# A change to a kernel

A Trainium2 kernel in raw Bass. Each change is traced through the code before it is run; then its result is given, and at the end why.

## The inputs

From the reference program:

~~~python
D_MODEL = 1024
BATCH = 1
SEQ = 256
DEPTH = 2
CTX_LEN = 256
GRID_W = 64
HEAD_DIM = 64
SSM_WIDTH = 512
SSM_GROUP = 16
SSM_GROUPS = SSM_WIDTH // SSM_GROUP
SSM_STATE = 64
DT_MIN = 0.001
DT_MAX = 0.1
GQA_HEADS = 8
GQA_KV_HEADS = 2
GQA_WIDTH = GQA_HEADS * HEAD_DIM
GQA_KV_WIDTH = GQA_KV_HEADS * HEAD_DIM
NA_HEADS = 8
NA_WIDTH = NA_HEADS * HEAD_DIM
NA_WIN_H = 8
NA_WIN_W = 16
Q_BLOCK = 128
ROPE_BASE = 10000.0
N_BRANCH = 3
IN_WIDTHS = (SSM_WIDTH, GQA_WIDTH, GQA_KV_WIDTH, GQA_KV_WIDTH, NA_WIDTH, NA_WIDTH, NA_WIDTH, N_BRANCH * D_MODEL)
IN_WIDTH = sum(IN_WIDTHS)
N_EXPERTS = 16
N_EXPERT_GROUPS = 4
EXPERTS_PER_GROUP = N_EXPERTS // N_EXPERT_GROUPS
TOP_K = 2
EXPERT_FF = 512
NORM_EPS = 1e-6
kernel_name = "hybrid_s5_gqa_natten_moe_dit"
~~~

The reference program's inputs, by name, type and shape:

~~~text
x: float32 [1, 256, 1024]
c: float32 [1, 1024]
ctx: float32 [1, 256, 1024]
c_ctx: float32 [1024]
w_mod: float32 [2, 1024, 6144]
b_mod: float32 [2, 6144]
norm1_g: float32 [2, 1024]
norm2_g: float32 [2, 1024]
w_in: float32 [2, 1024, 5888]
ssm_lam_re: float32 [2, 2, 32, 64]
ssm_lam_im: float32 [2, 2, 32, 64]
ssm_log_dt: float32 [2, 2, 32]
ssm_b_re: float32 [2, 2, 32, 64, 16]
ssm_b_im: float32 [2, 2, 32, 64, 16]
ssm_c_re: float32 [2, 2, 32, 16, 64]
ssm_c_im: float32 [2, 2, 32, 16, 64]
ssm_d: float32 [2, 512]
ssm_w_glu: float32 [2, 512, 512]
gqa_q_norm_g: float32 [2, 64]
gqa_k_norm_g: float32 [2, 64]
na_rpb: float32 [2, 8, 15, 31]
w_branch: float32 [2, 3, 512, 1024]
w_out: float32 [2, 1024, 1024]
router_w: float32 [1024, 16]
router_b: float32 [16]
moe_w_gate: float32 [2, 16, 1024, 512]
moe_w_up: float32 [2, 16, 1024, 512]
moe_w_down: float32 [2, 16, 512, 1024]
final_norm_g: float32 [1024]
~~~

## The kernel

This version passes the check below. Parts that the changes do not touch are left out, as marked.

~~~python
import math
from contextlib import ExitStack
import numpy as np
import concourse.bass as bass
from concourse import mybir
F32 = mybir.dt.float32
ALU = mybir.AluOpType
ACT = mybir.ActivationFunctionType
AX = mybir.AxisListType
P = 128
D = 1024
KD = D // P
CTX, LAT = 256, 256
NTOK = CTX + LAT
LAYERS = 2
GRID_W = 64
GRID_H = LAT // GRID_W
HD = 64
HEADS = 8
WID = 512
KW = WID // P
WIN_W = 16
RPB_ROWS, RPB_COLS = 15, 31
RPB_PAD = 2 * GRID_W - 1
NGRP, GRP, NST = 32, 16, 64
STEP = P // GRP
NCH = NTOK // STEP
# ... lines 28 to 34 stand in the diff
KF = 4
EPS = 1e-6
FAR = 1e30
# ... lines 38 to 41 left out
MOD1 = 4
# ... lines 43 to 54 left out
    at, out = 0, {}
# ... lines 56 to 60 left out
SSM, N_SSM = columns(("lre", NGRP), ("lim", NGRP), ("ldt", NGRP), ("bre", NGRP * GRP), ("bim", NGRP * GRP),
# ... lines 62 to 80 left out
def next_mod(l, q):
    return [IN_ROUND[q]] if l + 1 < LAYERS and q in IN_ROUND else []
# ... lines 83 to 89 left out
SHARED = (6, 7)
def in_loop(fill, q):
    return fill[IN_LOOP:IN_LOOP + 2] if q == 0 else fill[IN_LOOP + 1 + q:IN_LOOP + 2 + q]
# ... lines 93 to 95 left out
def slot_steps(l):
    fill = projections(l)
    mod = lambda of, n: [((of, "mr", n, half), [("mod", of, n, half)]) for half in range(2)]
    def projected(job):
        _, kind, m = (*job, 0)[:3]
# ... lines 101 to 108 left out
    for job in fill[:IN_LOOP]:
# ... lines 110 to 113 left out
        for job in in_loop(fill, q):
# ... lines 115 to 125 left out
def slot_tables(l):
    steps = slot_steps(l)
    last = {name: i for i, (_, names) in enumerate(steps) for name in names}
    at = {name: i for i, name in enumerate(dict.fromkeys(n for _, names in steps for n in names))}
    order, done, release = list(at), 0, {}
    for i, (job, names) in enumerate(steps):
        n = done
        while n < len(order) and last[order[n]] < i:
            n += 1
        release[job], done = n - done, n
        assert all(at[name] < done + RING for name in names), job
    assert done == len(order)
    return at, release
# ... lines 139 to 146 stand in the diff
    return counts
ON_SP = 2
def tile_jobs():
    names = []
    for l in range(LAYERS):
        names += [(l, "ms1"), (l, "ms1_sum")] if l == 0 else [(l, "ms1")]
        if l == 0:
            names += mod_jobs(0, range(MOD1))
        names += [(l, "u", m) for m in range(KW)]
        fill = projections(l)
        names.append(fill[0])
        for q in range(NQ + 1):
            names += [(l, "wt", q, 0), (l, "wt", q, 1)] if q < NQ else []
            names += [(l, "st", q - 1)] if q else []
# ... lines 161 to 175 stand in the diff
        for kind, *at in mix_order():
            names += [(l, "glu", *at)] if kind == "glu" else [(l, "gate", *at), (l, "br", *at)]
        names += [(l, "wo", m) for m in range(KD)]
        names += [(l, "ms2"), (l, "ms2_sum"), (l, "rt"), (l, "rt_sum")]
        names += [(l, "ht", t, n) for t in range(0 if l == 0 else CTX // P, NTOK // P) for n in range(2)]
        names += [(l, "rank")]
    names.append((LAYERS, "ms1"))
    return {n: i for i, n in enumerate(names)}
# ... lines 184 to 191 left out
    def __call__(self, ins, more=0):
# ... lines 193 to 195 left out
def spread(ap, axis, n):
    v = ap.unsqueeze(axis)
    shape = list(v.shape)
    shape[axis] = n
    return v.broadcast_to(shape)
def backbone(nc, xT, wpack, misc, ssm, dskip, rpb, const, outT):
    ctx = ExitStack()
    with ctx:
        def sb(name, shape):
            return ctx.enter_context(nc.sbuf_tensor(name, shape, F32))
        def sem(name):
            return ctx.enter_context(nc.semaphore(name))
        def sems(name, n):
            return [sem(f"{name}{i}") for i in range(n)]
        u_dram = nc.dram_tensor("u_scratch", [STEP, KW, P, NCH], F32, kind="Internal").ap()
        y_dram = nc.dram_tensor("y_scratch", [STEP, KW, P, NCH], F32, kind="Internal").ap()
# ... lines 212 to 218 left out
        qa = sb("qa", [P, KW, NTOK])
        ka = sb("ka", [P, NTOK])
# ... lines 221 to 231 left out
        qrt = sb("qrt", [P, LAT])
# ... lines 233 to 239 left out
        def cut(start, shape, parts=P):
            n = int(np.prod(shape))
            assert start + n <= ARENA, (start, shape)
            v = arena[0:parts, start:start + n]
            if len(shape) > 1:
                names = "abcd"[:len(shape)]
                v = v.rearrange(f"p ({' '.join(names)}) -> p {' '.join(names)}", **dict(zip(names, shape)))
            return v, start + n
        a0 = 0
# ... lines 249 to 258 stand in the diff
        a8s, a0 = cut(a0, [2, 2, NGRP])
        pwb, a0 = cut(a0, [2, STEP + 1, NGRP])
        a64s, a0 = cut(a0, [2, 2, NGRP])
        dsk, a0 = cut(a0, [NQ, GRP])
        up, a1 = cut(a0, [KW, STEP * NCH])
        wm, a1 = cut(a1, [2, GQ, GRP, STEP])
        wt, a1 = cut(a1, [2, GQ, P])
        wtmp, a1 = cut(a1, [GQ, GRP, STEP])
        cp, a2 = cut(a0, [2, 2 * GQ, NPOS, GRP])
        ctmp, a2 = cut(a2, [GQ, NPOS, GRP])
        zs, _ = cut(SSM["bre"].start, [(2 * STEP - 1) * GRP])
# ... lines 270 to 274 left out
        bias, a4 = cut(a3, [2, HEADS, GRID_H, GRID_W])
        probs, a5 = cut(a4, [LAG + 1, 2, NTOK])
        pt, a5 = cut(a5, [2, 2, NTOK // P, P])
        yt, a5 = cut(a5, [KW, STEP * NCH])
        mg, _ = cut(a3, [KD, NTOK])
# ... lines 280 to 316 left out
        turn_ps = ctx.enter_context(nc.psum_tensor("turn_ps", [P, 2, 512], F32))
        out_ps = ctx.enter_context(nc.psum_tensor("out_ps", [P, 2, 512], F32))
# ... lines 319 to 325 left out
        slot_in = sems("slot_in", RING)
        slot_used = sem("slot_used")
        tile_full, tile_free = sems("tile_full", BANKS), sems("tile_free", BANKS)
        turn_full, turn_free = sems("turn_full", 2), sems("turn_free", 2)
        out_full, out_free = sems("out_full", 2), sems("out_free", 2)
        dve_link, act_link, pool_link = sem("dve_link"), sem("act_link"), sem("pool_link")
        csil_zero, csil_done, mod_done = sem("csil_zero"), sem("csil_done"), sem("mod_done")
        sq_done, hx_done, h_done, h_odd = sem("sq_done"), sem("hx_done"), sem("h_done"), sem("h_odd")
# ... lines 334 to 339 stand in the diff
        pow_done, cp_done, zd_done, tm_in = sem("pow_done"), sem("cp_done"), sem("zd_done"), sem("tm_in")
        qsq_done, qnorm_done, rope_done = sem("qsq_done"), sem("qnorm_done"), sem("rope_done")
        bias_in = sem("bias_in")
# ... lines 343 to 345 left out
        twin_in, rest_in = sems("twin_in", RING), sems("rest_in", RING)
        spread_out, filled, hot_done = sem("spread_out"), sem("filled"), sem("hot_done")
        first_full, first_done = sem("first_full"), sem("first_done")
        per_block = lambda name: [sem(f"{name}_{l}") for l in range(LAYERS)]
# ... lines 350 to 357 left out
        rows_in = sems("rows_in", NTOK // P)
# ... lines 359 to 365 left out
        def c(name):
            return con[:, CON[name]]
        def s_(name):
            return sm[:, SSM[name]]
        def bank(job):
            return tile_ps[:, JOB[job] % BANKS, :]
        def wait_full(eng, job, beyond=0):
            n = JOB[job]
            eng.wait_ge(tile_full[n % BANKS], n // BANKS + 1 + beyond)
        def wait_taken(eng, job, beyond=0):
            n = JOB[job]
            eng.wait_ge(tile_free[n % BANKS], n // BANKS + 1 + beyond)
        def wait_bank(pe, job, beyond=0):
            n = JOB[job]
            if n >= BANKS:
                pe.wait_ge(tile_free[n % BANKS], n // BANKS + beyond)
        def full(job, ins):
            ins.then_inc(tile_full[JOB[job] % BANKS], 1)
        def free(job, ins):
            ins.then_inc(tile_free[JOB[job] % BANKS], 1)
# ... lines 386 to 402 left out
        mod_order = [(k[0], k[2]) for k in JOB if k[1:2] == ("mr",)]
        n_before = [0, len(pairs[0])]
        sq_before = [0, KD, 2 * KD, (2 + NTOK // P) * KD, (3 + NTOK // P) * KD]
        n_spread = [2 * NTOK // P, 2 * NTOK // P + 2 * LAT // P]
        block = ctx.enter_context(nc.Block())
        @block.sync
        def _(sp):
            sp.dma_start(con[:], const_dram).then_inc(const_in, 16)
            sp.dma_start(mis[:], misc.rearrange("l p n -> p l n")).then_inc(const_in, 16)
            sp.dma_start(x[:], xT.rearrange("(k p) n -> p k n", p=P)).then_inc(const_in, 16)
# ... lines 413 to 418 stand in the diff
                    sp.wait_ge(down_full[l - 1], before(sp, NEXP - SHELVES) * 2)
                for n in range(RING):
                    load(ring[:, n, :], slot_in[n], first + n)
                at = RING
                def next_slots(to):
                    for n in range(at, to):
                        sp.wait_ge(slot_used, base + n - RING + 1)
                        load(ring[:, n % RING, :], slot_in[n % RING], first + n)
# ... lines 427 to 437 stand in the diff
                sp.wait_ge(glu_done, (l + 1) * KW)
                for n in range(RING):
# ... lines 440 to 442 left out
                for n in range(RING):
                    held = (n_static - 1 - n) // RING * RING + n
                    sp.wait_ge(slot_used, base + held + 1)
                    load(ring[:, n, :], slot_in[n], first + n_static + n)
                wait_full(sp, (l, "wo", KD - 1))
                for n in range(N_EARLY[l], N_READY[l]):
                    load(rest_of[l][n], rest_in[n], first + n_static + 2 * RING + n)
                if N_READY[l] < RING:
                    sp.wait_ge(spread_out, 16 * n_spread[l])
                    sp.wait_ge(hrow_ready[l], 2)
                    for n in range(N_READY[l], RING):
                        load(rest_of[l][n], rest_in[n], first + n_static + 2 * RING + n)
                sp.wait_ge(route_done, l + 1)
                for e in range(SHELVES, NEXP):
                    last = before(sp, e - 1 if e == NEXP - 1 else e - SHELVES + 1)
                    for n in range(RING):
                        if n == 0:
                            sp.wait_ge(gu_full[l], last * GU_STEPS[l])
                        if n == 4:
                            sp.wait_ge(down_full[l], last * DOWN_STEPS[l])
                        load(shelf_slots(l, e)[n], shelf_in(l, e, n)[0], first + n_static + e * RING + n)
            for m in range(KD):
                sp.wait_ge(fin_done, m + 1)
                sp.dma_start(outT[m * P:(m + 1) * P, :], h[:, m, CTX:]).then_inc(stored, 16)
            sp.wait_ge(stored, 16 * KD)
        @block.tensor
        def _(pe):
            def mm(out, lhsT, rhs, start=True, stop=True):
                return nc.tensor.matmul(out, lhsT, rhs, start=start, stop=stop)
# ... lines 472 to 479 left out
            def product(job, terms, out=None, begin=True, end=True):
                if begin:
                    wait_bank(pe, job)
                out = bank(job) if out is None else out
                for k, (lhsT, rhs) in enumerate(terms):
                    ins = mm(out, lhsT, rhs, k == 0, k == len(terms) - 1)
                    if k == 0 and begin:
                        begin_job(job, ins)
                if end:
                    full(job, ins)
# ... lines 490 to 518 left out
            def modulation_columns(l, n):
                wait_taken(pe, (l, "mr", n))
# ... lines 521 to 541 left out
            def experts_on_chip(l):
# ... lines 543 to 596 left out
                for n, v in enumerate((place_diag, part_diag)):
                    pe.wait_ge(diag_done, n + 1)
                    mm(tile_ps[:, 2 + n, :], c("model_mean"), v).then_inc(spread_full, 1)
# ... lines 600 to 622 left out
            for l in range(LAYERS):
# ... lines 624 to 645 left out
                fill = projections(l)
                projection(fill[0], c0)
                for q in range(NQ + 1):
# ... lines 649 to 657 left out
                    if q:
# ... lines 659 to 664 left out
                        for g in range(GQ):
                            for r in range(2):
                                ins = mm(bank(job)[:, (r * GQ + g) * NCH:(r * GQ + g + 1) * NCH], wt[:, r, g, :],
                                         ug[:, o * GQ + g, :])
                        full(job, ins)
                    if q < NQ - 1:
                        projection(fill[1 + q], c0)
                for job in fill[NQ:IN_LOOP]:
                    projection(job, c0)
                def late_modulation(q):
                    modulation_columns(l, MOD1 + q - 1)
                    for n in next_mod(l, q):
# ... lines 677 to 682 stand in the diff
                        o = q - 1
                        fwd, bwd = out_ps[:, 0, :], out_ps[:, 1, :]
                        if l * NQ + o:
                            pe.wait_ge(y_free, l * NQ + o)
                        pe.wait_ge(tm_in, 16 * GQ * (l * NQ + o + 1))
                        pe.wait_ge(carried, l * NQ + o + 1)
                        for g in range(GQ):
                            G = o * GQ + g
                            cols = slice(g * NCH, (g + 1) * NCH)
# ... lines 692 to 718 stand in the diff
                        product((l, "qk_ms", q), [(c("head_mean"), qsq[:, t:])], bank((l, "qk_ms", q))[:, t:])
                    for n in next_mod(l, q):
                        modulation_columns(l + 1, n)
                    for job in in_loop(fill, q):
# ... lines 723 to 734 stand in the diff
                        wait_taken(pe, (l, kind, m))
                for n in range(len(us) + LAG + 1):
                    if n < len(us):
                        br, i, q0, nk = us[n]
                        qq, kk = (qa[:, i], ka[:, :]) if br == 0 else (qn[:, i], kn[:, i])
# ... lines 740 to 921 left out
        def _(act):
            A = nc.scalar.activation
            link = Link(act, act_link)
            def copy(job, out, src):
                wait_full(act, job)
                free(job, nc.scalar.copy(out, src))
# ... lines 928 to 934 left out
            def modulate(nn, which, c0):
                for k in range(KD):
                    act.wait_ge(hx_done, nn * KD + k + 1)
                    for s in range(c0 // CTX, 1 if c0 == 0 and k % 2 else 2):
                        ins = A(h[:, k, s * CTX:(s + 1) * CTX], h[:, k, s * CTX:(s + 1) * CTX], ACT.Identity,
                                scale=amuls[:, nn // 2, which, k, s:s + 1],
                                bias=mods[:, nn // 2, 3 * which, k, s:s + 1])
# ... lines 942 to 947 left out
            def copy_projection(job, c0):
# ... lines 949 to 958 left out
                elif kind == "kn":
                    copy(job, kn[:, m, :], bank(job))
                else:
                    copy(job, vn[:, m, :], bank(job))
# ... lines 963 to 965 left out
            def trigonometry(l):
                act.wait_ge(trig_in, 2 * l + 1)
                A(t8[:, 1], t8[:, 1], ACT.Exp).then_inc(trig_out, 1)
# ... lines 969 to 981 stand in the diff
                if m == 0:
                    for i in range(KW):
                        wait_taken(act, (l, "qa", i))
                    wait_taken(act, (l, "ka"))
                else:
                    wait_full(act, (l, "qk_ms", m - 1))
                A(qsq[:, t:], src, ACT.Square).then_inc(qsq_done, 1)
# ... lines 989 to 991 left out
            def experts_on_chip(l):
                def copy_rows_in(r):
                    act.wait_ge(row_full, r + 1)
                    nc.scalar.copy(hrow1, tile_ps[:, 1, 0:256]).then_inc(hrow_ready[l], 1)
# ... lines 996 to 1000 left out
                with act.Fori(0, before(act, NEXP)) as r:
# ... lines 1002 to 1004 left out
                    nc.scalar.copy(hidT1.rearrange("p f n -> p (f n)"), tile_ps[:, 2, 0:4 * BS1]).then_inc(hidT_done[l], 1)
                    copy_rows_in(r + 2)
                    act.wait_ge(down_full[l], r + 1)
                    nc.scalar.copy(ysb1, tile_ps[:, 3, 0:256]).then_inc(y_taken[l], 1)
                for k in range(KD):
                    act.wait_ge(moe_done, l * NTOK // P * KD + k + 1)
                    A(h[:, k, CTX:], x[:, k, CTX:], ACT.Square).then_inc(sq_done, 1)
# ... lines 1012 to 1015 left out
            for l in range(LAYERS):
# ... lines 1017 to 1039 left out
                act.dma_start(ug, u_dram.rearrange("j t (a g) c -> (t a) j (g c)", g=NGRP)).then_inc(ug_in, 16)
                fill = projections(l)
                copy_projection(fill[0], c0)
                for q in range(NQ + 1):
                    for r in range(2 if q < NQ else 0):
                        job = (l, "wt", q, r)
                        wait_full(act, job)
                        if q:
                            wait_full(act, (l, "st", q - 1))
                        free(job, nc.scalar.copy(wt[:, r].rearrange("p g n -> p (g n)"), bank(job)))
                    if q < NQ - 1:
                        copy_projection(fill[1 + q], c0)
                for job in fill[NQ:IN_LOOP]:
                    copy_projection(job, c0)
                head_squares(l, 0, c0)
                for q in range(NQ + 1):
# ... lines 1056 to 1063 stand in the diff
                        for g in range(GQ - ON_SP):
                            act.dma_start(tm[:, q % 2, g], lag_rows(g)).then_inc(tm_in, 16)
                    if q == NQ:
                        for n in next_mod(l, q):
                            copy_rows(l + 1, n)
                    if q < NQ:
                        for n in next_mod(l, q):
# ... lines 1071 to 1079 left out
                act.wait_ge(y_free, (l + 1) * NQ)
                act.dma_start(y_dram.rearrange("j t (a g) c -> (j t a) g c", g=NGRP), ug).then_inc(y_out, 16)
                us = pairs[l]
                for n in range(len(us) + LAG + 2):
                    if n < len(us):
                        N, nk = n_before[l] + n, us[n][3]
                        for half in range(2):
# ... lines 1087 to 1090 left out
                            free((l, "sc", n, half),
                                 A(probs[:, N % (LAG + 1), half, 0:nk], bank((l, "sc", n, half))[:, 0:nk], ACT.Exp,
                                   bias=smx[:, 0, at:at + 1], accum_out=smx[:, 1, at:at + 1]))
                    if LAG <= n < len(us) + LAG:
                        N, nk = n_before[l] + n - LAG, us[n - LAG][3]
# ... lines 1096 to 1113 stand in the diff
                for t in range(KW):
                    src = yt[:, t].rearrange("p (j c) -> p c j", j=STEP)[:, c0 // STEP:, :]
                    A(z[:, t, c0:].rearrange("p (c j) -> p c j", j=STEP), src, ACT.Gelu_apprx_tanh)\
# ... lines 1117 to 1119 left out
                for n, (kind, *at) in enumerate(order):
# ... lines 1121 to 1141 left out
                nc.scalar.copy(hrow[:, 512:D], first_bank[0][BS:P]).then_inc(first_done, 1)
                act.wait_ge(first_full, 2 * l + 2)
                act.wait_ge(turned_in[l], 1)
                nc.scalar.copy(hrow[:, 512:D], first_bank[1][BS:P]).then_inc(hrow_ready[l], 1)
                act.wait_ge(route_done, l + 1)
                act.wait_ge(filled, 32)
                with act.Fori(0, before(act, NEXP)) as r:
# ... lines 1149 to 1157 left out
                    nc.scalar.copy(ysb, y_bank).then_inc(y_taken[l], 1)
# ... lines 1159 to 1167 left out
                for n, t in enumerate(range(c0 // P, NTOK // P)):
                    act.wait_ge(rows_in[t], 32 * (l + 1 if t >= CTX // P else 1))
# ... lines 1170 to 1174 left out
        def into_steps(dve, link, l, q):
            job = (l, "st", q)
            gs = slice(q * GQ, (q + 1) * GQ)
# ... lines 1178 to 1186 left out
        def _(dve):
            link = Link(dve, dve_link)
            TT, TS, STT, CP = dve.tensor_tensor, dve.tensor_scalar, dve.scalar_tensor_tensor, dve.tensor_copy
            def angles(l):
# ... lines 1191 to 1200 left out
                TS(th, th, PI_BELOW, -PI_BELOW, ALU.min, ALU.max).then_inc(trig_in, 1)
            def discretise(l):
# ... lines 1203 to 1229 left out
                bre, bim = (s_(k).rearrange("p (g h) -> p g h", h=GRP) for k in ("bre", "bim"))
                nrb, nib = spread(nr, 2, GRP), spread(ni, 2, GRP)
                tb = wtmp.rearrange("p a b c -> p (a b c)")[:, 0:NGRP * GRP].rearrange("p (g h) -> p g h", h=GRP)
                link(TT(bb[:, 0], bre, nrb, ALU.mult))
                link(TT(tb, bim, nib, ALU.mult))
                link(TT(bb[:, 0], bb[:, 0], tb, ALU.subtract))
                link(TT(bb[:, 1], bim, nrb, ALU.mult))
                link(TT(tb, bre, nib, ALU.mult))
# ... lines 1238 to 1245 stand in the diff
                    fr, fi = spread(v[:, 0, n], 1, n), spread(v[:, 1, n], 1, n)
                    tp = sst.rearrange("p a b g n -> p (a b g n)")[:, 0:n * NGRP].rearrange("p (n g) -> p n g", n=n)
                    link(TT(v[:, 0, hi], v[:, 0, lo], fr, ALU.mult))
                    link(TT(tp, v[:, 1, lo], fi, ALU.mult))
                    link(TT(v[:, 0, hi], v[:, 0, hi], tp, ALU.subtract))
                    link(TT(v[:, 1, hi], v[:, 0, lo], fi, ALU.mult))
                    link(TT(tp, v[:, 1, lo], fr, ALU.mult))
# ... lines 1253 to 1262 stand in the diff
                            link(ins)
            def both_parts(v, re, im):
                link(CP(v[:, 0], spread(re, 1, 2)))
                link(TS(v[:, 1, 0], im, -1.0, None, ALU.mult))
                link(CP(v[:, 1, 1], im))
            def carry_powers():
                both_parts(a8s, pw[:, 0, STEP], pw[:, 1, STEP])
                link(dve.memset(pwb[:, 0, 0], 1.0))
                link(dve.memset(pwb[:, 1, 0], 0.0))
                link(CP(pwb[:, :, 1], pw[:, :, STEP]))
# ... lines 1273 to 1276 left out
                link(TT(tmp[1], now[:, ::-1], factors[1], ALU.mult))
                link(TT(nxt, nxt, tmp[0], ALU.add))
                link(TT(nxt, nxt, tmp[1], ALU.add))
# ... lines 1280 to 1293 stand in the diff
                for j in range(1, STEP):
                    step(st[:, j + 1], st[:, j], factors, [sst[:, k] for k in range(2)])
                readout_rows(l, 0)
# ... lines 1297 to 1299 left out
            def readout_part(q):
                gs = slice(q * GQ, (q + 1) * GQ)
                tmp = sst.rearrange("p a b g n -> p (a b g n)")[:, 0:GQ * NPOS * GRP]
                tmp = tmp.rearrange("p (g n h) -> p g n h", g=GQ, n=NPOS)
                pv = [spread(pws[:, r, :, gs].rearrange("p n g -> p g n"), 3, GRP) for r in range(2)]
# ... lines 1305 to 1308 left out
                TT(out, out, tmp, ALU.subtract).then_inc(cp_other, 1)
            def carry_in(q):
                gs = slice(q * GQ, (q + 1) * GQ)
# ... lines 1312 to 1337 left out
            def route(l, c0):
# ... lines 1339 to 1410 left out
                if l:
                    CP(place1, rt[:, R_ROW:R_ROW + 2, t0:, 0]).then_inc(place_step, 1)
                    TS(tab[:, 1:NEXP + 1], total, 1.0 / bs, None, ALU.mult).then_inc(route_done, 1)
                    return
                link(CP(rows[:, :, t0:], rt[:, R_ROW:R_ROW + 2, t0:, 0]))
                TS(tab[:, 1:NEXP + 1], total, 1.0 / bs, None, ALU.mult).then_inc(route_done, 1)
# ... lines 1417 to 1425 left out
            def experts_on_chip(l):
# ... lines 1427 to 1430 left out
                def join_marks(r):
                    dve.wait_ge(place_step, 2 * r + 2)
                    TT(hot1, at_slot[:, 0], at_slot[:, 1], ALU.add).then_inc(hot_done, 1)
                    TS(place1, place1, float(BS1), None, ALU.subtract).then_inc(place_step, 1)
                def turned(r):
                    dve.wait_ge(turned_in[l], r + 1)
                    CP(hsT1.rearrange("p a n -> p (a n)"), tile_ps[:, 1, 256:512]).then_inc(hsT_done[l], 1)
                CP(slot1, c("slot")).then_inc(share_step, 1)
# ... lines 1439 to 1448 left out
                with dve.Fori(0, before(dve, NEXP)) as r:
# ... lines 1450 to 1458 left out
                    TS(slot1, slot1, float(BS1), None, ALU.add).then_inc(share_step, 1)
# ... lines 1460 to 1463 left out
                for k in range(KD):
                    xt = x[:, k, CTX:]
# ... lines 1466 to 1471 stand in the diff
                wait_full(dve, job)
                free(job, TT(v, bank(job)[:, 0:8].rearrange("p (t s) -> p t s", s=2),
                             spread(mis[:, l, MISC["bmod"]][:, 4 * n:4 * n + 4], 2, 2), ALU.add))
                for last, which, since in ((MOD1 - 1, 0, 0), (NMOD - 1, 1, MOD1)):
                    if n == last:
                        for i in range(since, n + 1):
                            wait_taken(dve, (l, "mc", i))
                        gain = spread(mis[:, l, MISC[("n1", "n2")[which]]], 2, 2)
# ... lines 1480 to 1482 left out
            for l in range(LAYERS):
# ... lines 1484 to 1498 left out
                def copy_input(m):
                    job = (l, "u", m)
                    wait_full(dve, job)
                    free(job, CP(up[:, m].rearrange("p (j c) -> p j c", j=STEP)[:, ::-1],
                                 bank(job).rearrange("p (c j) -> p j c", j=STEP)))
                for m in range(KW - 1):
                    copy_input(m)
                for q in range(NQ):
# ... lines 1507 to 1513 stand in the diff
                    link(TT(wm[:, 0], wm[:, 0], wtmp, ALU.subtract))
                    link(TT(wm[:, 1], pv[0], bv[1], ALU.mult))
                    link(TT(wtmp, pv[1], bv[0], ALU.mult))
# ... lines 1517 to 1528 left out
                wait_taken(dve, (l, "st", NQ - 1))
                scan_blocks(l)
                for q in range(NQ + 1):
                    if q in SHARED:
                        dve.wait_ge(cp_other, l * len(SHARED) + SHARED.index(q) + 1)
# ... lines 1534 to 1539 left out
                    if q:
                        o = q - 1
                        v = ug[:, o * GQ:(o + 1) * GQ].rearrange("p g c -> p (g c)")
                        dve.wait_ge(y_full, l * NQ + o + 1)
                        link(CP(v, out_ps[:, 1, 0:GQ * NCH]))
                        TT(v, v, out_ps[:, 0, 0:GQ * NCH], ALU.add).then_inc(y_free, 1)
                    if 0 < q < NQ:
                        modulation_block(l, MOD1 + q - 1)
                    for n in next_mod(l, q):
                        modulation_block(l + 1, n)
# ... lines 1550 to 1555 stand in the diff
                        n = l * (KW + 1) + q + 1
# ... lines 1557 to 1570 stand in the diff
                        br, i, q0, nk = us[n]
                        N = n_before[l] + n
                        for half in range(2):
                            job = (l, "sc", n, half)
                            wait_full(dve, job)
                            if br == 1 and q0 >= CTX:
                                v = bank(job)[:, CTX:NTOK]
                                b = bias[:, (q0 - CTX) // P, 2 * i + half].rearrange("p r c -> p (r c)")
# ... lines 1579 to 1593 left out
                    if 0 <= part < 2:
                        dve.wait_ge(bias_in, 16 * GRID_H * (l + 1))
# ... lines 1596 to 1600 left out
                for n, (kind, *at) in enumerate(mix_order()):
# ... lines 1602 to 1609 left out
                    wait_taken(dve, (l, "gate", hf, b, m))
# ... lines 1611 to 1642 left out
                def copy_rows_in(r):
                    dve.wait_ge(turned_in[l], r + 1)
                    CP(hsT.rearrange("p k n -> p (k n)"), rows_bank).then_inc(hsT_done[l], 1)
                dve.wait_ge(first_full, 2 * l + 1)
                CP(hrow[:, 0:512], first_bank[0][0:BS]).then_inc(first_done, 1)
                copy_rows_in(0)
                dve.wait_ge(first_full, 2 * l + 2)
                CP(hrow[:, 0:512], first_bank[1][0:BS]).then_inc(hrow_ready[l], 1)
# ... lines 1651 to 1656 left out
                def add_rows(n):
# ... lines 1658 to 1660 left out
                    for k in range(KD):
                        xt = x[:, k, t * P:(t + 1) * P]
                        STT(xt, (turn_ps, out_ps)[n % 2][:, k // 4, k % 4 * P:(k % 4 + 1) * P],
                            mod[:, 5, k, t * P // CTX:t * P // CTX + 1], xt, ALU.mult, ALU.add).then_inc(moe_done, 1)
# ... lines 1665 to 1678 left out
        def _(pool):
# ... lines 1680 to 1691 left out
            for l in range(LAYERS):
                modulate_odd(2 * l, 0)
                pool.wait_ge(pow_done, l + 1)
                wait_full(pool, (l, "st", NQ - 1))
                wait_full(pool, (l, "wt", NQ - 1, 1))
                cre, cim = (s_(k).rearrange("p (g h) -> p g h", h=GRP) for k in ("cre", "cim"))
                for q in range(NQ):
                    gs = slice(q * GQ, (q + 1) * GQ)
                    if q >= 2:
                        pool.wait_ge(y_full, l * NQ + q - 1)
                    pv = [spread(pws[:, r, :, gs].rearrange("p n g -> p g n"), 3, GRP) for r in range(2)]
# ... lines 1703 to 1706 left out
                    if q in SHARED:
                        TT(o0, o0, ctmp, ALU.add).then_inc(cp_done, 1)
                    else:
# ... lines 1710 to 1712 left out
                        TT(o1, o1, ctmp, ALU.subtract).then_inc(cp_done, 1)
                    pool.wait_ge(cp_done, l * NQ + q + 1)
# ... lines 1715 to 1752 left out
                with pool.Fori(2, n_blocks + 1) as r:
                    pool.wait_ge(turned_in[l], r)
                    pool.dma_start(hrow, sorted_in[bass.ds(r * BS, BS)]).then_inc(hrow_in[l], 16)
# ... lines 1756 to 1764 left out
def constants(c, c_ctx, router_w, router_b, final_norm_g):
# ... lines 1766 to 1770 left out
    rot = np.zeros((P, P), np.float32)
# ... lines 1772 to 1840 left out
def kernel(x, c, ctx, c_ctx, w_mod, b_mod, norm1_g, norm2_g, w_in,
# ... lines 1842 to 1865 left out
    rpb = np.zeros((LAYERS, HEADS, RPB_ROWS, RPB_PAD), f32)
# ... lines 1867 to 1880 left out
~~~

## The check

Each version is built for the chip and then run in the instruction-level simulator with its race detector on. The run must end, and the outputs must be finite and agree with the reference within bounds. A version can fail by a data race, a semaphore race, a deadlock, NaN or inf, wrong values, a read of memory that it has not written, or a refusal by the build. The simulator fills memory that was never written with NaN and refuses most reads of bytes that still belong to an earlier tile.

## Change 1, to the kernel above

~~~diff
--- before.py
+++ after.py
@@ -28,7 +28,7 @@
 NCC = CTX // STEP
 GQ = 4
 NQ = NGRP // GQ
-NPOS = STEP + 2
+NPOS = STEP + 1
 NB = NCH // STEP
 NEXP, EGRP = 16, 4
 EXP_GROUPS = NEXP // EGRP
@@ -139,8 +139,8 @@
 def used_before_round(l):
     fill, counts, done, q = projections(l), [], 0, 0
     for job, _ in slot_steps(l):
-        while q < NQ and (job[1:] in [("mr", n, 0) for n in [MOD1 + q]] or
-                          job in in_loop(fill, q) or (job[0] == l + 1 and job[2] in next_mod(l, q))):
+        while q <= NQ and (job[1:] in [("mr", n, 0) for n in [MOD1 + q]] or job[1] == "gate" or
+                           job in in_loop(fill, q) or (job[0] == l + 1 and job[2] in next_mod(l, q))):
             counts.append(done)
             q += 1
         done += RELEASE[l].get(job, 0)
@@ -161,15 +161,14 @@
             names += fill[1 + q:2 + q] if q < NQ - 1 else []
         names += fill[NQ:IN_LOOP]
         for q in range(NQ + 1):
-            names += [(l, "z", q, 0), (l, "z", q, 1)] if q < NQ else []
             late = [(l, "mc", MOD1 + q - 1)] if q else []
             late += [(l + 1, "mr", n) for n in next_mod(l, q)]
             names += late
+            names += [(l, "rope", q - 1)] if 0 < q <= KW + 1 else []
             names += [(l, "qk_ms", q)] if q <= KW else []
             names += [(l + 1, "mc", n) for n in next_mod(l, q)]
             names += in_loop(fill, q)
             names += [(l, "mr", MOD1 + q)] if q < NQ else []
-            names += [(l, "rope", q)] if q <= KW else []
         n_pairs = len(attention_pairs(l))
         for u in range(n_pairs + LAG + 1):
             names += [(l, "sc", u, 0), (l, "sc", u, 1)] if u < n_pairs else []
@@ -249,10 +248,11 @@
         sm, a0 = cut(a0, [N_SSM])
         ug, a0 = cut(a0, [NGRP, NCH])
         st, a0 = cut(a0, [STEP + 1, 2, NGRP, NB])
+        bb_on, _ = cut(a0, [(2 * NGRP + 1) * GRP])
         bb, a0 = cut(a0, [2, NGRP, GRP])
         pw, a0 = cut(a0, [2, STEP + 1, NGRP])
         into = st[:, STEP]
-        pww, a0 = cut(a0, [2, STEP, NGRP])
+        pww, a0 = cut(a0, [2, NGRP, STEP])
         pws, a0 = cut(a0, [2, NPOS, NGRP])
         t8, a0 = cut(a0, [12, NGRP])
         sst, a0 = cut(a0, [2, 2, NGRP, NB])
@@ -334,6 +334,7 @@
         ssm_in = sem("ssm_in")
         u_out, ug_in, y_out, y_in = sem("u_out"), sem("ug_in"), sem("y_out"), sem("y_in")
         wm_done, carried = sem("wm_done"), sem("carried")
+        z_full, z_free = sems("z_full", 2), sems("z_free", 2)
         y_full, y_free = sem("y_full"), sem("y_free")
         trig_in, trig_out = sem("trig_in"), sem("trig_out")
         cp_other = sem("cp_other")
@@ -413,6 +414,13 @@
             def load(dst, arrived, n):
                 src = wpack[n].rearrange("p (k n) -> p k n", k=dst.shape[1]) if len(dst.shape) == 3 else wpack[n] if isinstance(n, int) else wpack[bass.ds(n, 1)].rearrange("a p n -> (a p) n")
                 sp.dma_start(dst, src).then_inc(arrived, 16)
+            def load_bias(l, r):
+                line = (l * GRID_H + r) * HEADS * GRID_H
+                sp.dma_start(
+                    bias[(r % 2) * GRID_W:(r % 2 + 1) * GRID_W, r // 2].rearrange("p h r c -> p (h r) c"),
+                    bass.AP(tensor=rpb.tensor, offset=line * GRID_W * RPB_PAD + GRID_W - 1,
+                            ap=[[RPB_PAD - 1, GRID_W], [GRID_W * RPB_PAD, HEADS * GRID_H], [1, GRID_W]]))\
+                    .then_inc(bias_in, 16)
             for l in range(LAYERS):
                 first, n_static, base = FIRST[l], N_STATIC[l], USED[l]
                 if l:
@@ -427,11 +435,20 @@
                     return to
                 for q, used in enumerate(used_before_round(l)):
                     at = next_slots(min(used + RING, n_static))
+                    if q == NQ:
+                        break
                     sp.wait_ge(zd_done, 2 * (l * NQ + q + 1))
                     if q >= 2:
                         sp.wait_ge(y_full, l * NQ + q - 1)
                     for g in range(GQ - ON_SP, GQ):
                         sp.dma_start(tm[:, q % 2, g], lag_rows(g)).then_inc(tm_in, 16)
+                sp.wait_ge(y_free, (l + 1) * NQ)
+                for r in range(GRID_H):
+                    load_bias(l, r)
+                sp.wait_ge(y_out, 16 * (l + 1))
+                for t in range(KW):
+                    sp.dma_start(yt[:, t].rearrange("p (j c) -> p j c", j=STEP),
+                                 y_dram[:, t].rearrange("j p c -> p j c")).then_inc(y_in, 16)
                 next_slots(n_static)
                 for o in range(2):
                     sp.wait_ge(out_free[o], (l + 1) * KW)
@@ -677,6 +694,21 @@
                         modulation(l + 1, n, l)
                 lower, upper = slice(0, NST), slice(NST, P)
                 for q in range(NQ + 1):
+                    if q < NQ:
+                        pe.wait_ge(cp_done, l * NQ + q + 1)
+                        if q in SHARED:
+                            pe.wait_ge(cp_other, l * len(SHARED) + SHARED.index(q) + 1)
+                        if l * NQ + q:
+                            for n in range(2):
+                                pe.wait_ge(z_free[n], l * NQ + q)
+                        for r in range(2):
+                            for g in range(GQ):
+                                at_q, at_g = (q % 2) * GQ + g, (r * NGRP + q * GQ + g) * GRP
+                                for n, (d, lags) in enumerate(((lower, slice(0, STEP)), (upper, slice(1, NPOS)))):
+                                    ins = mm(turn_ps[32 * g:32 * g + 32, n, 0:P], bb_on[d, at_g:at_g + 32],
+                                             cp[d, r, at_q, lags].rearrange("p a b -> p (a b)"), r == 0, r == 1)
+                                    if (g, r) == (GQ - 1, 1):
+                                        ins.then_inc(z_full[n], 1)
                     if q == NQ:
                         late_modulation(q)
                     if q:
@@ -692,27 +724,19 @@
                             for d, to in ((lower, fwd), (upper, bwd)):
                                 mm(to[:, cols], tm[d, o % 2, g, :], ug[d, G, :], True, False)
                             for r in range(2):
-                                co = cp[:, r, (o % 2) * GQ + g, 1:STEP + 1].rearrange("p a b -> p (a b)")
-                                mm(fwd[:, cols], co[lower], st[lower, 0:STEP, r, G].rearrange("p j b -> p b j"), False, r == 1)
-                                s = st[upper, 0:STEP, r, G].rearrange("p j (a b) -> p a b j", a=2)[:, :, ::-1, ::-1]
-                                b = mm(bwd[:, cols], co[upper], s, False, r == 1)
-                        b.then_inc(y_full, 1)
-                    if q < NQ:
-                        pe.wait_ge(cp_done, l * NQ + q + 1)
-                        if q in SHARED:
-                            pe.wait_ge(cp_other, l * len(SHARED) + SHARED.index(q) + 1)
-                        for n in range(2):
-                            wait_bank(pe, (l, "z", q, n))
-                        for r in range(2):
-                            for g in range(GQ):
-                                at_q = (q % 2) * GQ + g
-                                for n, (d, lags) in enumerate(((lower, slice(0, STEP)), (upper, slice(2, NPOS)))):
-                                    ins = mm(bank((l, "z", q, n))[32 * g:32 * g + GRP, 0:P], bb[d, r, q * GQ + g, :],
-                                             cp[d, r, at_q, lags].rearrange("p a b -> p (a b)"), r == 0, r == 1)
-                                    if (g, r) == (GQ - 1, 1):
-                                        full((l, "z", q, n), ins)
+                                at_o = (o % 2) * GQ + g
+                                co = [cp[d, r, at_o, lags].rearrange("p a b -> p (a b)")
+                                      for d, lags in ((lower, slice(1, NPOS)), (upper, slice(0, STEP)))]
+                                mm(fwd[:, cols], co[0], st[lower, 0:STEP, r, G].rearrange("p j b -> p b j"), False, r == 1)
+                                back = st[upper, 0:STEP, r, G].rearrange("p j (a b) -> p a b j", a=2)[:, :, ::-1, ::-1]
+                                ins = mm(bwd[:, cols], co[1], back, False, r == 1)
+                        ins.then_inc(y_full, 1)
                     if 0 < q < NQ:
                         late_modulation(q)
+                    if 0 < q <= KW + 1:
+                        pe.wait_ge(qnorm_done, l * (KW + 1) + q)
+                        v = qa[:, q - 1, CTX:] if q - 1 < KW else ka[:, CTX:]
+                        product((l, "rope", q - 1), [(c("rot"), v)], bank((l, "rope", q - 1))[:, 0:LAT])
                     if q <= KW:
                         t = c0 if q < KW else 0
                         pe.wait_ge(qsq_done, l * (KW + 1) + q + 1)
@@ -723,12 +747,9 @@
                         projection(job, c0)
                     if q < NQ:
                         modulation(l, MOD1 + q, l)
-                    if q <= KW:
-                        pe.wait_ge(qnorm_done, l * (KW + 1) + q + 1)
-                        v = qa[:, q, CTX:] if q < KW else ka[:, CTX:]
-                        product((l, "rope", q), [(c("rot"), v)], bank((l, "rope", q))[:, 0:LAT])
                 us = pairs[l]
-                pe.wait_ge(y_free, (l + 1) * NQ)
+                for taken in (y_free, *z_free):
+                    pe.wait_ge(taken, (l + 1) * NQ)
                 pe.wait_ge(rope_done, (l + 1) * (KW + 1))
                 for m in range(KW):
                     for kind in ("qn", "kn", "vn"):
@@ -969,13 +990,6 @@
                 act.wait_ge(trig_in, 2 * l + 2)
                 A(t8[:, 4], t8[:, 2], ACT.Sin).then_inc(trig_out, 1)
                 A(t8[:, 5], t8[:, 2], ACT.Sin, scale=0.5).then_inc(trig_out, 1)
-            def load_bias(l, r):
-                line = (l * GRID_H + r) * HEADS * GRID_H
-                act.dma_start(
-                    bias[(r % 2) * GRID_W:(r % 2 + 1) * GRID_W, r // 2].rearrange("p h r c -> p (h r) c"),
-                    bass.AP(tensor=rpb.tensor, offset=line * GRID_W * RPB_PAD + GRID_W - 1,
-                            ap=[[RPB_PAD - 1, GRID_W], [GRID_W * RPB_PAD, HEADS * GRID_H], [1, GRID_W]]))\
-                    .then_inc(bias_in, 16)
             def head_squares(l, m, c0):
                 t = c0 if m < KW else 0
                 src = qa[:, m, t:] if m < KW else ka[:, t:]
@@ -1056,8 +1070,8 @@
                     if q < NQ:
                         if q:
                             act.wait_ge(tm_in, 16 * GQ * (l * NQ + q))
-                        job = (l, "z", q, 0)
-                        copy(job, zs[:, (STEP - 1) * GRP:], bank(job)[:, 0:P])
+                        act.wait_ge(z_full[0], l * NQ + q + 1)
+                        nc.scalar.copy(zs[:, (STEP - 1) * GRP:], turn_ps[:, 0, 0:P]).then_inc(z_free[0], 1)
                         act.wait_ge(zd_done, 2 * (l * NQ + q + 1))
                         if q >= 2:
                             act.wait_ge(y_full, l * NQ + q - 1)
@@ -1096,18 +1110,11 @@
                         act.wait_ge(turn_full[1], N + 1)
                         nc.scalar.copy(pt[:, N % 2, 1, 0:nk // P].rearrange("p t n -> p (t n)"), turn_ps[:, 1, 0:nk])\
                             .then_inc(turn_free[1], 1)
-                    line = n // 2 if l == 0 and n % 2 == 0 else n if l else None
-                    if line in range(GRID_H):
-                        load_bias(l, line)
-                    if line in range(GRID_H, GRID_H + KW):
-                        t = line - GRID_H
-                        act.wait_ge(y_out, 16 * (l + 1))
-                        act.dma_start(yt[:, t].rearrange("p (j c) -> p j c", j=STEP),
-                                      y_dram[:, t].rearrange("j p c -> p j c")).then_inc(y_in, 16)
                     B = n - LAG - 2
                     if B >= 0 and us[B][2] == NTOK - P:
                         br, i = us[B][0:2]
                         O = (l * 2 + br) * KW + i
+                        act.wait_ge(y_out, 16 * (l + 1))
                         act.wait_ge(out_full[O % 2], 2 * (O // 2 + 1))
                         nc.scalar.copy(bo[1 + br][:, i, c0:], out_ps[:, O % 2, c0:]).then_inc(out_free[O % 2], 1)
                 act.wait_ge(y_in, 16 * KW * (l + 1))
@@ -1238,8 +1245,8 @@
                 link(TT(bb[:, 1], bb[:, 1], tb, ALU.add))
                 powers(pw)
                 F, B = slice(0, NST), slice(NST, P)
-                link(CP(pww[F], pw[F, :, 0:STEP]))
-                link(CP(pww[B], pw[B, :, 0:STEP][:, :, ::-1]))
+                link(CP(pww[F], pw[F, :, 0:STEP].rearrange("p r j g -> p r g j")))
+                link(CP(pww[B], pw[B, :, 0:STEP][:, :, ::-1].rearrange("p r j g -> p r g j")))
             def powers(v):
                 for n in (1, 2, 4):
                     lo, hi = slice(1, n + 1), slice(n + 1, 2 * n + 1)
@@ -1253,10 +1260,10 @@
                     link(TT(v[:, 1, hi], v[:, 1, hi], tp, ALU.add))
             def readout_powers(l):
                 F, B = slice(0, NST), slice(NST, P)
-                for d, at in ((F, slice(0, STEP + 1)), (B, slice(1, NPOS))):
+                for d in (F, B):
                     for r, sign in ((0, 1.0), (1, -1.0)):
                         src = pw[d, r] if d is F else pw[d, r][:, ::-1]
-                        ins = TS(pws[d, r, at], src, sign, None, ALU.mult)
+                        ins = TS(pws[d, r], src, sign, None, ALU.mult)
                         if (d, r) == (B, 1):
                             ins.then_inc(pow_done, 1)
                         else:
@@ -1280,14 +1287,14 @@
             def readout_rows(l, q):
                 if q:
                     dve.wait_ge(tm_in, 16 * GQ * (l * NQ + q))
-                job = (l, "z", q, 1)
-                back = bank(job)[:, 0:P]
+                back = turn_ps[:, 1, 0:P]
                 mid = slice((STEP - 1) * GRP, STEP * GRP)
-                wait_full(dve, job)
+                n = l * NQ + q + 1
+                dve.wait_ge(z_full[1], n)
                 CP(zs[:, 0:(STEP - 1) * GRP], back[:, 0:(STEP - 1) * GRP]).then_inc(zd_done, 1)
-                wait_taken(dve, (l, "z", q, 0))
-                free(job, TT(zs[:, mid], zs[:, mid], back[:, mid], ALU.add))
-                wait_taken(dve, job)
+                dve.wait_ge(z_free[0], n)
+                TT(zs[:, mid], zs[:, mid], back[:, mid], ALU.add).then_inc(z_free[1], 1)
+                dve.wait_ge(z_free[1], n)
                 TT(zs[:, mid], zs[:, mid], dsk[:, q, :], ALU.add).then_inc(zd_done, 1)
             def scan_blocks(l):
                 factors = [spread(a8s[:, k], 3, NB) for k in range(2)]
@@ -1466,6 +1473,15 @@
                     STT(xt, sum_bank[k // 2][:, k % 2 * 256:(k % 2 + 1) * 256], mods[:, l, 5, k, 1:2], xt, ALU.mult, ALU.add)\
                         .then_inc(moe_done, 1)
                 dve.wait_ge(moe_done, l * NTOK // P * KD + KD)
+            def rotated(l, m):
+                v = qa[:, m, CTX:] if m < KW else ka[:, CTX:]
+                dve.wait_ge(qnorm_done, l * (KW + 1) + m + 1)
+                job = (l, "rope", m)
+                wait_full(dve, job)
+                free(job, TT(qrt[:], bank(job)[:, 0:LAT], c("sin"), ALU.mult))
+                link(TT(v, v, c("cos"), ALU.mult))
+                wait_taken(dve, job)
+                TT(v, v, qrt[:], ALU.add).then_inc(rope_done, 1)
             def modulation_block(l, n):
                 job = (l, "mc", n)
                 v = mods[:, l].rearrange("p a k s -> p (a k) s")[:, 4 * n:4 * n + 4]
@@ -1507,7 +1523,7 @@
                     gs = slice(q * GQ, (q + 1) * GQ)
                     if q:
                         wait_full(dve, (l, "wt", q - 1, 1))
-                    pv = [spread(pww[:, r, :, gs].rearrange("p j g -> p g j"), 2, GRP) for r in range(2)]
+                    pv = [spread(pww[:, r, gs], 2, GRP) for r in range(2)]
                     bv = [spread(bb[:, r, gs, :], 3, STEP) for r in range(2)]
                     link(TT(wm[:, 0], pv[0], bv[0], ALU.mult))
                     link(TT(wtmp, pv[1], bv[1], ALU.mult))
@@ -1550,6 +1566,8 @@
                     if q + 1 in SHARED:
                         dve.wait_ge(y_full, l * NQ + q)
                         readout_part(q + 1)
+                    if 0 < q <= KW + 1:
+                        rotated(l, q - 1)
                     t = c0 if q < KW else 0
                     v, g = (qa[:, q], qg8[:, 0:1]) if q < KW else (ka[:, :], ms("kg"))
                     if q <= KW:
@@ -1557,14 +1575,6 @@
                         wait_taken(dve, (l, "qk_ms", q))
                         link(dve.reciprocal(qrs[:, t:], qrs[:, t:]))
                         STT(v[:, t:], v[:, t:], g, qrs[:, t:], ALU.mult, ALU.mult).then_inc(qnorm_done, 1)
-                    if q <= KW:
-                        dve.wait_ge(qnorm_done, n)
-                        job = (l, "rope", q)
-                        wait_full(dve, job)
-                        free(job, TT(qrt[:], bank(job)[:, 0:LAT], c("sin"), ALU.mult))
-                        link(TT(v[:, CTX:], v[:, CTX:], c("cos"), ALU.mult))
-                        wait_taken(dve, job)
-                        TT(v[:, CTX:], v[:, CTX:], qrt[:], ALU.add).then_inc(rope_done, 1)
                 us = pairs[l]
                 for n in range(len(us) + LAG + 1):
                     if n < len(us):
~~~

### Trace

Step 1. The hunks in order.
- NPOS 10→9: `pws`, `cp`, `ctmp` sizes.
- `used_before_round`: a ninth count.
- `tile_jobs`: "z" jobs removed, "rope" q-1 placed before "qk_ms" q.
- Arena: `bb_on` [1040] over `bb` and the start of `pw`; `pww` becomes [2, NGRP, STEP].
- Semaphores `z_full`, `z_free` (two each).
- SP: `load_bias` and the `yt` loads arrive from ACT, behind `y_free` and `y_out`.
- PE: z goes first in a round, into `turn_ps`; `y` uses new `cp` positions; rope comes one round later; `z_free` is waited on before attention.
- ACT: z copy from `turn_ps`; bias/yt loads removed; `y_out` wait before `bo`.
- DVE: `pww` order, `readout_powers`, `readout_rows`, `rotated`.

Step 2. Are the positions right after the shrink? STEP = 8. Forward position n holds power n. Backward `src = pw[d, r][:, ::-1]` now fills all of `pws[d, r]`, so position n holds power 8-n; before, it sat at n+1. z backward took slice(2,10), powers 7..0; it now takes slice(1,9), positions 1..8, powers 7..0. y backward took 1..8, powers 8..1; it now takes slice(0,8), powers 8..1. Forward z uses 0..7 and forward y 1..8, both unchanged. Both sides of the TS are [64, 9, 32]. The `sst` temporary needs 4·9·16 = 576, less than before.

Step 3. `pww`. `CP(pww[F], pw[F, :, 0:STEP].rearrange("p r j g -> p r g j"))` has both sides [64, 2, 32, 8]. `pww[:, r, gs]` is [P, 4, 8], and spread on axis 2 gives [P, 4, 16, 8], the shape that the old rearranged view gave. The reversal for B still acts on j before the rearrange.

Step 4. `bb_on`. at_g = (r·32 + G)·16. For r=0, G=0 the columns are 0..31: group 0 and group 1's columns. For r=0, G=31 they are 496..527, running into `bb[1, 0]`. For r=1, G=31 they are 1008..1039, whose last 16 are `pw[0, 0, 0:16]`, because `pw` is cut directly after `bb`. Is that ever unwritten? `CP(pww[F], pw[F, :, 0:STEP])` and its B twin already read power 0 on all partitions, so it is written if the passing kernel is legal, and PE's `cp_done` wait follows `pow_done`, which follows those writes. Rows 16..31 of each quadrant receive a finite product with the next group. This makes all 128 rows of `turn_ps[:, n, 0:P]` written before ACT copies them whole.

Could layer 1's rewrite of `bb` and `pw` race with layer 0's last z? DVE waited `z_full[1]` and `z_free[0]` (which follows `z_full[0]`) for q=7 long before `discretise(1)`. Ordered.

Step 5. PSUM legality of z. Output partitions 32g..32g+31 form one quadrant, and K is 64 from partition 0 or 64. Bank 0 gets only the lower row tile, bank 1 only the upper one. The Trainium skill's PSUM page makes a two-row-tile write to one bank × quadrant the danger; that does not occur here. For each quadrant r=0 starts and r=1 accumulates. The starts of other g values lie in other quadrants, and that page clears bits per bank × quadrant, so no partial sum is lost.

Step 6. z handshake. At q=0, l=0 there is no `z_free` wait and `turn_ps` is idle in the printed code. At q=1 PE needs both `z_free` at 1: ACT's copy, and DVE's `TT(zs[:, mid]...)`, which follows the CP of bank 1 in DVE order. At q=7 it needs 7. Before attention both must be 8, so transposes cannot overwrite unread rows. Layer 1, q=0 waits for 8, while `add_rows` of layer 0 reads `turn_ps` later than that; but layer 1's input comes from `x` after those adds, so the z matmuls follow them. On `zs`, ACT writes columns 112..239 and DVE 0..111; the shared 112..127 is touched by DVE only after `z_free[0]`. Reuse waits for `tm_in` on both engines. Each semaphore has one incrementing engine.

Step 7. Does z before y deadlock? z(q) needs `cp_done` q+1. Pool for q≥2 waits `y_full` l·NQ+q-1, that is y(q-2), issued in PE round q-1. For q=6, `cp_other` comes from DVE round 5, which waits `y_full` 5, y(4), in PE round 5. z(q) needs z(q-1) drained; ACT's copy then needs `tm_in` for q-2, whose DMAs follow zd of q-2. y(q-1) needs tm of q-1, dependent on z(q-1) only. No edge points to a later PE round.

Step 8. Bank order. The names per round are late mc and next mr, rope q-1, qk_ms q, next mc, in_loop, mr. PE issues `late_modulation`, rope q-1, qk_ms, columns, projection, modulation: the same sequence. Rope m = 0..4 falls in rounds 1..5. PE waits `qnorm_done` l·5+q, equal to m+1, produced in DVE round m. DVE round q runs `modulation_block`, then `rotated(q-1)`, then the qk_ms part, matching PE. `rotated` rewrites `v` only after the rope bank is full, so PE has read it; `qrt` of m+1 is written after a self-wait on `qnorm_done`, whose increment is behind the last read of `qrt`. The final `rope_done` total is still 5 per layer.

Step 9. The ninth count. After q=7 is counted at or before ("mr", 11, 0), q is 8, and the next match is an in_loop or next_mod job of round 8, or the first "gate". SP then waits only for releases made before that job. Does anything in that wait need SP's later loads? If the gate is the first slot job after the rounds, the releases counted belong to rounds already issued. Whether a "glu" step with slots precedes it lies in left-out `slot_steps` lines, so this stays open without a printed fault. The tm DMAs of q=7 are already issued, so `y_free` 8 can arrive.

Step 10. SP's bias writes. The old issue point was after `y_free` on ACT and after score 0; the new one is after `y_free` alone. Which arena reads could still run? y(7)'s reads of `tm`, `st`, `cp`, `ug` end before DVE's last add; z(7)'s reads end before `zd_done`, which SP waits for; the tm DMAs land before y. ACT's store of `ug` may still run, but the old bias load was not behind `y_out` either, and the start a3 is left out; no printed overlap shows. `yt` loads do wait `y_out` 16·(l+1). Totals: `bias_in` 4·16 per layer and `y_in` 4·16, as their waiters ask. The `bo` copies keep an explicit `act.wait_ge(y_out, ...)` in place of the one removed with the loads.

After `yt`, `next_slots(n_static)` may block on gates, but nothing attention needs stands behind it.

Step 11. Weighing. The riskiest new access is PE's 32-column `bb_on` read past `bb` together with z in `turn_ps`. It is closed by power 0 of `pw` being written before `cp_done`, and by `for taken in (y_free, *z_free)` ahead of the transposes. What remains are left-out lines (a3, `slot_steps`). No fault was found on the printed lines; the forecast is that the version should pass.

Verdict before the run: it passes the check (chance of passing: 85 in 100).

### Result

The version passed the check. It also gave the right result on a Trainium2 chip.

## Why change 1 passed

A near version read memory that it had not written, or went out of bounds:

~~~text
RuntimeError: Attempt to read data for psum tensor turn_ps (id: 2) accessed memory that's partially uninitialized
~~~

From that version to this one:

~~~diff
--- before.py
+++ after.py
@@ -249,4 +249,5 @@
         ug, a0 = cut(a0, [NGRP, NCH])
         st, a0 = cut(a0, [STEP + 1, 2, NGRP, NB])
+        bb_on, _ = cut(a0, [(2 * NGRP + 1) * GRP])
         bb, a0 = cut(a0, [2, NGRP, GRP])
         pw, a0 = cut(a0, [2, STEP + 1, NGRP])
@@ -703,7 +704,7 @@
                         for r in range(2):
                             for g in range(GQ):
-                                at_q = (q % 2) * GQ + g
+                                at_q, at_g = (q % 2) * GQ + g, (r * NGRP + q * GQ + g) * GRP
                                 for n, (d, lags) in enumerate(((lower, slice(0, STEP)), (upper, slice(1, NPOS)))):
-                                    ins = mm(turn_ps[:, n][32 * g:32 * g + GRP, 0:P], bb[d, r, q * GQ + g, :],
+                                    ins = mm(turn_ps[32 * g:32 * g + 32, n, 0:P], bb_on[d, at_g:at_g + 32],
                                              cp[d, r, at_q, lags].rearrange("p a b -> p (a b)"), r == 0, r == 1)
                                     if (g, r) == (GQ - 1, 1):
~~~

Moving z into `turn_ps` could most easily have broken at rows 16..31 of each 32-row quadrant. ACT reads all 128 rows with `nc.scalar.copy(zs[:, (STEP - 1) * GRP:], turn_ps[:, 0, 0:P])`, and DVE reads `back = turn_ps[:, 1, 0:P]`. The four g blocks must therefore fill every row. `turn_ps[32 * g:32 * g + 32, n, 0:P]` with the 32-column `bb_on[d, at_g:at_g + 32]` does so: 4·32 = 128.

The near version wrote `32 * g:32 * g + GRP`, 16 rows per quadrant, 64 in all. Its message names `turn_ps` as "partially uninitialized". The first ACT or DVE read is the likely reader, since the message names none.

The rule, that a read may not touch unwritten PSUM, comes from the check and the message. Before the change, the same 16-row writes went to `tile_ps` banks, likely filled earlier by other jobs.

The wider operand stays in written memory: its last slice, columns 1008..1039, takes 16 values from power 0 of `pw`, which `CP(pww[F], ...)` and its B twin also read. The extra rows hold finite products; whether `lag_rows` reads them is not printed.

The trace in hindsight. Step 4 decided it: "makes all 128 rows" written. Its columns recount correctly: 0..31, 496..527, 1008..1039.

Step 6, "Each semaphore has one incrementing engine": true of `z_full` and `z_free`, but `tm_in`, named just before, is incremented by DMAs from both SP and ACT.

Step 7, "dependent on z(q-1) only": false. The `tm` DMAs on both SP and ACT also wait for `y_full` from round 2 on, and those on SP stand behind `next_slots`; the `y_full` waits point to earlier PE rounds.

Step 8, "matching PE": false for the next layer's block. DVE runs `modulation_block(l + 1, n)` before `rotated`, while PE issues those columns after `qk_ms`. It is harmless, since PE's rope needs from DVE only the preceding round's `qnorm_done`.

Steps 9 and 10 left `slot_steps` and a3 open, and step 10 leaned on the old bias load. The pass settles both for the inputs run; the cause stays unprinted.

To carry over. When a matmul output moves to a PSUM tensor that nothing has filled before, compare the rows it writes with the rows its readers take. If the stationary slice is widened to fill them, check that its last slice ends in written memory.
